# A change to a kernel

A Trainium2 kernel in raw Bass. Each change is traced through the code before it is run; then its result is given, and at the end why.

## The inputs

From the reference program:

~~~python
D_MODEL = 1024
BATCH = 1
SEQ = 512
DEPTH = 1
N_META = 16
EPS = 1e-6
DA_HEADS = 4
DA_HEAD_DIM = 64
DA_V_DIM = 2 * DA_HEAD_DIM
DA_WIDTH = DA_HEADS * DA_V_DIM
ROPE_THETA = 500000.0
ROPE_DIM = DA_HEAD_DIM // 4
Q_BLOCK = 128
GLA_HEADS = 4
GLA_DK = 64
GLA_DV = 128
GLA_WIDTH = GLA_HEADS * GLA_DV
GLA_GATE_RANK = 16
GLA_TAU = 16.0
GLA_CHUNK = 64
MIX_WIDTH = DA_WIDTH + GLA_WIDTH
IN_SIZES = (DA_HEADS * 2 * DA_HEAD_DIM, DA_HEADS * 2 * DA_HEAD_DIM, DA_WIDTH, GLA_HEADS * GLA_DK, GLA_HEADS * GLA_DK, GLA_WIDTH, GLA_WIDTH, GLA_GATE_RANK, GLA_GATE_RANK)
IN_WIDTH = sum(IN_SIZES)
PEER_HEADS = 8
PEER_NKEYS = 128
PEER_EXPERTS = PEER_NKEYS * PEER_NKEYS
PEER_KEY_DIM = 128
PEER_TOPK = 16
PEER_BLOCK = 256
POOL_WINDOWS = (2, 4, 8, 16)
POOL_GROUPS = len(POOL_WINDOWS)
POOL_WIDTH = D_MODEL
POOL_GROUP = POOL_WIDTH // POOL_GROUPS
SGU_CHUNK = 128
SGU_WIDTH = D_MODEL
SGU_HEADS = 8
SGU_HEAD_DIM = SGU_WIDTH // SGU_HEADS
N_BRANCHES = 2
D_FF = 2816
CONV_WIDTH = 3
def setup_inputs(seed=0):
    out = dict(first_inputs(seed))
    for name, value in second_inputs(seed + 1).items():
        if name != "x":
            out[name + "_2"] = value
    return out
def setup_inputs(seed=0):
    import zlib
    import numpy as np
    out = dict(_drawn_inputs(seed))
    spreads = {}
    factors = {'da_subln_w': 9.078,
     'gla_gate_b_f': 2.71,
     'gla_gate_b_b': 2.886,
     'gla_norm_w': 12.014,
     'final_norm_w': 7.257,
     'pool_scale_2': 8.485,
     'sgu_norm_2': 30.489,
     'b_spatial_2': 10.177,
     'conv_b_2': 4.41,
     'ple_norm_2': 200.0,
     'ln2_w': 12.604,
     'ffn_norm_2': 3.987}
    for name, (base, spread) in spreads.items():
        noise = np.random.default_rng([zlib.crc32(name.encode()), seed]).standard_normal(out[name].shape)
        drawn = base * np.exp(spread * noise) if base else spread * noise
        out[name] = jnp.asarray(drawn.astype(out[name].dtype))
    for name, factor in factors.items():
        out[name] = (out[name] * factor).astype(out[name].dtype)
    return out
~~~

## The kernel

This version passes the check below. Parts that the changes do not touch are left out, as marked.

~~~python
from contextlib import ExitStack
import concourse.bass as bass
import numpy as np
from concourse import mybir
P = 128
D = 1024
KC = D // P
T = 512
TT = T // P
M = 16
TM = T + M
HEADS = 4
DH = 64
ROPE = 8
LEVELS = (1, 2, 4, 8, 16, 32, 64, 128, 256)
NLEV = len(LEVELS)
SMALL = [s for s in LEVELS if s < P]
PH = 8
# ... lines 19 to 25 left out
WS = 64.0
GS = 16.0
ISW = 1.0 / WS
SLOTS = 4
N_Q, N_K, N_V, N_GV, N_GQ, N_GK, N_GR = 0, 4, 8, 12, 16, 18, 20
N_WO = 24
N_PQ = 32
# ... lines 33 to 90 left out
def build(nc, io, out):
# ... lines 92 to 94 left out
    with ctx:
        def sem(name):
            return ctx.enter_context(nc.semaphore(name))
        WORDS = 53200
        arena = ctx.enter_context(nc.sbuf_tensor("arena", [P, WORDS], f32))
        psum = ctx.enter_context(nc.psum_tensor("psum", [P, 8 * 512], f32))
# ... lines 101 to 111 left out
        def bank(b, n=512, off=0):
            return psum[:, b * 512 + off:b * 512 + off + n]
# ... lines 114 to 119 left out
        strip8 = base.take(P + 120)
# ... lines 121 to 127 left out
        small = base.take(64)
        ring = base.at
        wraw = v3(base.take(SLOTS * D), SLOTS)
# ... lines 131 to 134 left out
        xh = v3(base.take(KC * TM, f16), KC)
        xl = v3(base.take(KC * TM, f16), KC)
# ... lines 137 to 150 left out
        rtmp = v3(r.take(2 * T), 2)
        gv = v3(r.take(5 * T), 5)
        gq = v3(r.take(HEADS * T), HEADS)
        gk = v3(r.take(HEADS * TM), HEADS)
        sgr = v3(r.take(HEADS * T), HEADS)
        z32 = Region(r.at).take(TM)
        gT = v3(arena[:, r.at:r.at + 5 * T], 5)
# ... lines 158 to 162 left out
        gstd = v3(r.take(2 * P), 2)
        assert r.at <= FREE + HEADS * (T + TM)
        r = Region(ring)
        kt8, qt8 = (r.take((NLEV - 1) * T) for _ in range(2))
# ... lines 167 to 175 left out
        gTh, gTl = (v3(r.take(5 * T, f16), 5) for _ in range(2))
# ... lines 177 to 179 left out
        A = [v3(a[:, 0:TT * T], TT) for a in A_at]
# ... lines 181 to 275 left out
        slab_in = [sem(f"slab_in{i}") for i in range(SLOTS)]
        high_cut, low_cut, slab_done = sem("high_cut"), sem("low_cut"), sem("slab_done")
# ... lines 278 to 280 left out
        wz_cut = sem("wz_cut")
        dve_step, act_step, pool_step = sem("dve_step"), sem("act_step"), sem("pool_step")
        def slot(n):
            return n % SLOTS
# ... lines 285 to 307 left out
        class Norm:
# ... lines 309 to 324 left out
            def act(self, act, meanwhile=lambda: None):
                act.wait_ge(ss_done, self.i + 1)
                nc.scalar.activation(self.std, bank(self.b, TM if self.meta else P), ACT.Sqrt, bias=EPSC,
                                     scale=1.0 / D).then_inc(std_done, 1)
# ... lines 329 to 367 left out
            def dve(self, dve, dst=None, done=None):
# ... lines 369 to 376 left out
                for c in range(KC + 1):
# ... lines 378 to 383 left out
                    if c and self.cut:
                        dve.wait_ge(xh_done, self.nth * KC + c)
                        nc.vector.tensor_tensor(xl[:, c - 1, 0:self.cols], self.sq[:, c - 1, 0:self.cols],
                                                xh[:, c - 1, 0:self.cols], ALU.subtract).then_inc(xl_done, 1)
            def wait_cut(self, pe, c=KC - 1):
                pe.wait_ge(xl_done, self.nth * KC + c + 1)
# ... lines 390 to 396 stand in the diff
        zs = small[:, 12:16]
        rzs = small[:, 16:24]
        vss = small[:, 24:32]
        vrs = small[:, 32:40]
        PSC = small[:, 56:64]
# ... lines 402 to 405 left out
        def cut_high(act, g, s):
            act.wait_ge(slab_in[s], g * 16 + 16)
            wait(act, slab_done, g * SLOTS + (s + 1 - SLOTS))
            nc.scalar.activation(wh[:, s, :], wraw[:, s, :], ACT.Copy, scale=WS).then_inc(high_cut, 1)
        def cut_high_scaled(act, g, s):
            act.wait_ge(slab_in[s], g * 16 + 16)
            wait(act, slab_done, g * SLOTS + (s + 1 - SLOTS))
            nc.scalar.activation(wh[:, s, :], wraw[:, s, :], ACT.Copy, scale=WS).then_inc(slab_read, 1)
            act.wait_ge(slab_read, g * SLOTS + (s + 1 - LOW_POOL))
            nc.scalar.activation(wraw[:, s, :], wraw[:, s, :], ACT.Copy, scale=WS).then_inc(high_cut, 1)
        def cut_low(dve, g, s):
            dve.wait_ge(high_cut, g * SLOTS + (s + 1))
            nc.vector.scalar_tensor_tensor(out=wl[:, s, :], in0=wraw[:, s, :], scalar=WS, in1=wh[:, s, :],
                                           op0=ALU.mult, op1=ALU.subtract).then_inc(low_cut, 1)
        def cut_low_scaled(pool, g, s):
            pool.wait_ge(high_cut, g * SLOTS + (s + 1))
            nc.gpsimd.tensor_tensor(wl[:, s, :], wraw[:, s, :], wh[:, s, :], ALU.subtract).then_inc(low_cut, 1)
# ... lines 423 to 425 left out
            def upto(self, n):
                while self.n <= min(n, N_END - 1):
                    self.cut(self.eng, self.n // SLOTS, slot(self.n))
                    self.n += 1
# ... lines 430 to 432 left out
        def parts(ps, a_h, a_l, b_h, b_l, first, last):
            nc.tensor.matmul(ps, a_h, b_h, start=first, stop=False)
            nc.tensor.matmul(ps, a_h, b_l, start=False, stop=False)
            return nc.tensor.matmul(ps, a_l, b_h, start=False, stop=last)
        def chunk_pair(pe, n, banks, norm):
            for i in range(2):
                pe.wait_ge(low_cut, n + i + 1)
            for c in range(KC):
                norm.wait_cut(pe, c)
                for i in range(2):
                    last = parts(banks[i], *wslab(slot(n + i), c), xh[:, c, 0:T], xl[:, c, 0:T], c == 0, c == KC - 1)
                    if c == KC - 1:
# ... lines 445 to 452 stand in the diff
            sh = xh if sh is None else sh
            slo = xl if slo is None else slo
            pe.wait_ge(low_cut, n + 1)
            for c in range(kc) if half is None else range(half * kc // 2, (half + 1) * kc // 2):
                if norm is not None:
                    norm.wait_cut(pe, c)
                a = wslab(sl, c)
                last = parts(ps, *a, sh[:, c, 0:cols], slo[:, c, 0:cols], c == 0, c == kc - 1)
                if meta is not None:
                    last = parts(meta, *a, sh[:, c, T:TM], slo[:, c, T:TM], c == 0, c == kc - 1)
            if half != 0:
                last.then_inc(slab_done, 1)
        proj_out = sem("proj_out")
        rope_in, rope_mul, rope_out = sem("rope_in"), sem("rope_mul"), sem("rope_out")
        values_out = sem("values_out")
        z_done, z_out, gate_mm, gate_act, gate_out = (
            sem("z_done"), sem("z_out"), sem("gate_mm"), sem("gate_act"), sem("gate_out"))
        gate_cut = sem("gate_cut")
        sig_out, silu_out = sem("sig_out"), sem("silu_out")
# ... lines 472 to 475 left out
        osq_out, oss_done, ostd_out, oinv_out, oinv_spread, mixl_out = (
            sem("osq_out"), sem("oss_done"), sem("ostd_out"), sem("oinv_out"), sem("oinv_spread"),
            sem("mixl_out"))
        e_in, e_exp, kt_out, qt_out, lev_done, lev_out, lev_copied = (
            sem("e_in"), sem("e_exp"), sem("kt_out"), sem("qt_out"), sem("lev_done"),
            sem("lev_out"), sem("lev_copied"))
        em_in, em_exp, ktm_out, wide_done, wide_out, gav_done, gav_out = (
            sem("em_in"), sem("em_exp"), sem("ktm_out"), sem("wide_done"), sem("wide_out"), sem("gav_done"),
            sem("gav_out"))
        res_out = sem("res_out")
        NL = len(LEVELS)
        NS = len(SMALL)
        META = NL
        LEVEL_ORDER = (NS - 1, *range(NS - 1), NS, NS + 1)
# ... lines 490 to 495 stand in the diff
        def step(h, li):
            return h * NSTEP + STEPS.index(li)
        keys_in, pq_out, s_done, s_out, head_done, gsub_out, gexp_out = (
# ... lines 499 to 531 left out
        def expo(n, rows=P):
# ... lines 533 to 535 left out
        def need_level_free(eng, h, li):
            if li <= NS:
                eng.wait_ge(lev_done, (h - 1) * len(UNITS) + UNITS.index(li) + 1)
            else:
                eng.wait_ge(wide_done, h)
        def decayed(eng, do, h, li, src, dst, side, done):
            s = LEVELS[li]
            e = E[nth(h, li) % len(E)]
            eng.wait_ge(e_exp, step(h, li) + 1)
            if h >= 1:
                need_level_free(eng, h, li)
            for half in range(2):
                rows = slice(DH * half, DH * (half + 1))
                sd = side ^ half
                do.tensor_tensor(blocks(dst[li][rows, :], s, sd), blocks(src[rows, h, 0:T], s, sd),
                                 blocks(e[rows, :], s, sd), ALU.mult).then_inc(done, 1)
        block = ctx.enter_context(nc.Block())
        @block.sync
        def _(sp):
            sp.dma_start(X[:, :, T:TM], io["metaT"]).then_inc(meta_in, 16)
            for i in range(XL):
                c = slice(i * KC // XL, (i + 1) * KC // XL)
                sp.dma_start(X[:, c, 0:T], io["xT"][:, c, :]).then_inc(x_in[i], 16)
                if i == 0:
                    sp.dma_start(ones, io["ones"]).then_inc(ones_in, 16)
            sp.dma_start(vec, io["vec"]).then_inc(vecs_in, 16)
            for s in range(SLOTS):
                sp.dma_start(wraw[:, s, :], io["w"][s]).then_inc(slab_in[s], 16)
            for dst, name in ((ident, "ident"), (iota, "iota"), (perm, "perm"), (masks, "masks"), (ropec, "ropec"),
                              (ropes, "ropes"), (icnt, "icnt"), (io16, "io16"), (w2[0:DH], "w2"), (wz, "wz"), (strip, "strip"),
                              (steps, "steps"), (strip8, "strip8")):
                sp.dma_start(dst, io[name]).then_inc(consts_in, 16)
            def slabs(lo, hi):
                with sp.Fori(lo // SLOTS, hi // SLOTS) as g:
                    for s in range(SLOTS):
                        sp.wait_ge(low_cut, g * SLOTS + (s + 1 - SLOTS))
# ... lines 572 to 579 stand in the diff
            sp.wait_ge(g_done, GT * OCT * 2)
            for s in range(SLOTS):
                n = N_U + TAIL_AT // SLOTS * SLOTS + 2 * SLOTS + s
                sp.wait_ge(low_cut, n + 1 - SLOTS)
                sp.dma_start(wraw[:, s, :], io["w"][n]).then_inc(slab_in[s], 16)
            for s in range(GRP):
                sp.dma_start(vraw[:, s, :], io["v"][NK - GRP + s]).then_inc(vslab_in[s], 16)
            sp.wait_ge(g_stored[0], (GD + 1) // 2 * 16)
            sp.wait_ge(g_stored[1], GD // 2 * 16)
            def load_group(g, par, first=False):
                wait(sp, gated_out, (g - 1) * GRP)
# ... lines 591 to 595 left out
                for s in range(GRP):
                    sp.wait_ge(vlow_cut, g * GRP + (s + 1 - GRP))
                    sp.dma_start(vraw[:, s, :], io["v"][bass.ds(at + s, 1)].rearrange(
                        "a p n -> p (a n)")).then_inc(vslab_in[s], 16)
                    if not isinstance(g, int) or g > 1:
                        sp.wait_ge(gated_out, g * GRP + (s + 1 - GRP))
                    sp.wait_ge(act_stored[s], (g - 1) * 16 + 16)
# ... lines 603 to 625 left out
        def _(pe):
# ... lines 627 to 655 left out
            for part in range(2):
# ... lines 657 to 660 left out
                for g in range(4):
                    n = N_V + 4 * part + g
                    pe.wait_ge(low_cut, n + 1)
                    for c in range(2):
                        w_h, w_l = wslab(slot(n), c, 512)
                        for t in range(5):
                            cols = slice(t * P, (t + 1) * P) if t < TT else slice(T, TM)
                            b = value_bank(part, t)
                            if part == 1 and g + c == 0 and t >= 3:
                                pe.wait_ge(values_out, t - 2)
                            last = parts(psum[0:P if t < TT else M, b * 512:(b + 1) * 512],
# ... lines 672 to 695 stand in the diff
                        b = 4 + t if t < TT else 3
# ... lines 697 to 702 stand in the diff
                    u = 2 * turn + c
                    if u >= 2:
                        pe.wait_ge(exp_done, u - 1)
                    rows = slice(DH * c, DH * (c + 1))
                    a = q[rows, h, t * P:(t + 1) * P]
                    nc.tensor.matmul(bank(2 * c), a, k[rows, h, 0:T], start=True, stop=True)
                    nc.tensor.matmul(bank(2 * c + 1, M), a, k[rows, h, T:TM], start=True,
                                     stop=True).then_inc(score_done, 1)
# ... lines 711 to 716 stand in the diff
                    nc.tensor.transpose(bank(4 + par, P, j * P), pa[:, par, j * P:(j + 1) * P], ident)
                if turn >= 1:
                    pe.wait_ge(turn_out, turn)
                nc.tensor.transpose(psum[0:M, 6 * 512 + par * P:6 * 512 + (par + 1) * P],
                                    pa[:, par, T:TM], ident).then_inc(turn_done, 1)
            def mix_values(turn):
                h, t = divmod(turn, TT)
                pe.wait_ge(turn_out, turn + 1)
                if t == 0 and h >= 1:
                    pe.wait_ge(av_out, h)
                cols, qs = slice(h * P, (h + 1) * P), slice(t * P, (t + 1) * P)
                for j in range(TT):
# ... lines 729 to 742 stand in the diff
                h, li = divmod(n, NSTEP)[0], STEPS[n % NSTEP]
                if n >= 2:
                    pe.wait_ge(e_exp, n - 1)
                every = steps[:, NS + 2, :]
                for t in range(TT):
# ... lines 748 to 756 left out
                    rows = DH if li == META else P
# ... lines 758 to 764 left out
            pe.wait_ge(gate_cut, 1 + TT)
            for h in range(HEADS):
                cols = slice(h * P, h * P + DH)
                ps = bank(2, M, h * M)[0:DH]
                nc.tensor.matmul(ps, gTh[0:M, TT, cols], steps[0:M, NS, 0:M], start=True, stop=False)
                last = nc.tensor.matmul(ps, gTl[0:M, TT, cols], steps[0:M, NS, 0:M], start=False, stop=True)
            last.then_inc(em_in, 1)
            mix_values(HEADS * TT - 1)
            pe.wait_ge(turn_out, HEADS * TT)
# ... lines 774 to 788 stand in the diff
                    for t in range(TT):
                        g = h * TT + t
                        last = nc.tensor.matmul(bank(h, P, t * P), ident[:, 8 * g:8 * g + 1].to_broadcast([P, P]),
                                                gstd[:, k, :], start=True, stop=True)
                    last.then_inc(oinv_spread, 1)
            def head_values(h, j):
                if j == 0:
# ... lines 796 to 798 left out
                    if h >= 1:
                        pe.wait_ge(gav_out, h)
# ... lines 801 to 806 left out
            for h in range(HEADS):
                for i, li in enumerate(UNITS):
                    u = h * len(UNITS) + i
                    b = 4 + u % 2
                    if u >= 2:
                        ph, pi = divmod(u - 2, len(UNITS))
                        if UNITS[pi] in MASKED:
                            pe.wait_ge(lev_out, ph * len(MASKED) + MASKED.index(UNITS[pi]) + 1)
                        else:
                            pe.wait_ge(lev_copied, 3 * ph + (1 if UNITS[pi] == NS - 1 else 3))
# ... lines 817 to 829 left out
                    last.then_inc(lev_done, 1)
# ... lines 831 to 849 left out
                                     QT[NL - 1][:, off:off + 256], start=True, stop=True)
                pe.wait_ge(ktm_out, h + 2)
                nc.tensor.matmul(psum[0:M, 2 * 512:3 * 512], KTm[0:DH, h, :], QTm[0:DH, :], start=True,
# ... lines 853 to 868 stand in the diff
            for n in range(N_WO, N_PQ):
                i = n - N_WO
                if i >= 4:
                    pe.wait_ge(res_out, i - 3)
                chunk(pe, n, slot(n), bank(4 + n % 4), norm=Mixed() if i == 0 else None, half=1 if i < 4 else None)
# ... lines 874 to 985 left out
            for n in range(N_WP, N_SV):
                g = n - N_WP
                pe.wait_ge(low_cut, n + 1)
# ... lines 989 to 995 left out
                last.then_inc(slab_done, 1)
            for half in range(2):
                if half == 1:
                    pe.wait_ge(y_cut, KC)
                for g in range(4):
                    n = N_SV + 4 * half + g
                    pe.wait_ge(low_cut, n + 1)
                    for c in range(2):
                        w_h, w_l = wslab(slot(n), c, 512)
                        for t in range(TT):
                            cols = slice(t * P, (t + 1) * P)
                            last = parts(bank(4 * (1 - half) + t), xh[:, 2 * g + c, cols], xl[:, 2 * g + c, cols],
                                         w_h, w_l, g == 0 and c == 0, g == 3 and c == 1)
# ... lines 1009 to 1015 stand in the diff
                    last = nc.tensor.matmul(bank(6 + h % 2, P, t * P),
                                            V2[:, 2 * t + h // 4, h % 4 * P:(h % 4 + 1) * P],
# ... lines 1018 to 1110 left out
        def _(act):
            chain = Chain(act, act_step)
            cuts = Cuts(act, cut_high)
            act.wait_ge(pool_step, 1)
# ... lines 1115 to 1124 left out
            for n in range(N_Q, N_V):
                cuts.upto(n + 3)
                act.wait_ge(slab_done, n + 1)
                if n < N_K:
                    nc.scalar.activation(q[:, n, :], bank(n % 4), ACT.Copy, scale=ISW / 8).then_inc(rope_in, 1)
                else:
                    nc.scalar.activation(k[:, n - N_K, T:TM], bank(4 + n % 2, M), ACT.Copy, scale=ISW)
                    nc.scalar.activation(k[:, n - N_K, 0:T], bank(n % 4), ACT.Copy, scale=ISW).then_inc(rope_in, 1)
            act.wait_ge(consts_in, 208)
            nc.scalar.activation(wzh.rearrange("p a b -> p (a b)"), wz, ACT.Copy, scale=WS).then_inc(wz_cut, 1)
            for part in range(2):
                cuts.upto(N_V + 4 * part + 7)
                act.wait_ge(slab_done, N_V + 4 * part + 4)
                dst = (dv, gv)[part]
                for t in range(5):
                    rows = P if t < TT else M
# ... lines 1141 to 1147 stand in the diff
                    rows = slice(DH * c, DH * (c + 1))
# ... lines 1149 to 1181 stand in the diff
            for t in tiles_in:
# ... lines 1183 to 1191 stand in the diff
                if turn >= TT:
                    act.wait_ge(av_done, turn - TT + 1)
                nc.scalar.activation(aT[:, 0:TT, t * P:(t + 1) * P], v3(bank(4 + par), TT), ACT.Copy)
                nc.scalar.activation(aT[0:M, TT, t * P:(t + 1) * P],
                                     psum[0:M, 6 * 512 + par * P:6 * 512 + (par + 1) * P],
                                     ACT.Copy).then_inc(turn_out, 1)
            def head_out(h):
                act.wait_ge(av_done, TT * (h + 1))
                nc.scalar.activation(otmp[:, h, :], bank(7), ACT.Copy).then_inc(av_out, 1)
            for turn in range(HEADS * TT):
                for c in range(2):
                    u = 2 * turn + c
                    act.wait_ge(max_done, u + 1)
                    if turn >= 2:
                        act.wait_ge(diff_done, turn - 1)
# ... lines 1207 to 1223 stand in the diff
                                 scale=1.0 / (16 * GS)).then_inc(em_exp, 1)
            head_out(HEADS - 1)
            def step_exp(n):
                h, li = divmod(n, NSTEP)[0], STEPS[n % NSTEP]
                act.wait_ge(e_in, n + 1)
                if li == META:
                    if h >= 1:
                        act.wait_ge(wide_done, h)
                    dst = Em[0:DH, :]
# ... lines 1233 to 1235 left out
                        act.wait_ge(kt_out, 2 * (u - len(E) + 1))
                        act.wait_ge(qt_out, 2 * (u - len(E) + 1))
                    dst = E[u % len(E)]
# ... lines 1239 to 1250 stand in the diff
                act.wait_ge(gav_done, h + 1)
                if h == 0:
                    act.wait_ge(mixl_out, 1)
                nc.scalar.activation(otmp[:, h, :], bank(3), ACT.Copy).then_inc(gav_out, 1)
            def near_copy(h):
                u = h * len(UNITS)
                act.wait_ge(lev_done, u + 1)
                if h >= 2:
                    act.wait_ge(gav_done, h - 1)
                nc.scalar.activation(Adiag[h % 2], v3(bank(4 + u % 2), TT), ACT.Copy).then_inc(lev_copied, 1)
            def pair_copy(h):
                u = (h + 1) * len(UNITS) - 1
                act.wait_ge(lev_done, u + 1)
                src = v3(bank(4 + u % 2), TT)
                for odd in range(2):
                    nc.scalar.activation(pairs(h % 2, odd), src[:, odd::2, :], ACT.Copy).then_inc(lev_copied, 1)
            def wide_copy(h):
                act.wait_ge(wide_done, h + 1)
                for half in range(2):
                    off = T // 2 if half == 0 else 0
                    nc.scalar.activation(A[h % 2][:, 2 * half:2 * half + 2, off:off + 256], v3(bank(half), 2),
                                         ACT.Copy).then_inc(wide_out, 1)
                nc.scalar.activation(Am[h % 2][0:M, :], psum[0:M, 2 * 512:3 * 512], ACT.Copy).then_inc(wide_out, 1)
            for n in range(1, HEADS * NSTEP + 3):
                h, p = divmod(n, NSTEP)
                if n < HEADS * NSTEP:
# ... lines 1277 to 1282 stand in the diff
                    near_copy(h)
                if n == 2:
                    head_squares(0, aT)
                if n == 4:
# ... lines 1287 to 1296 stand in the diff
                cuts.upto(n + 3)
                act.wait_ge(res_out, n - N_WO + 1)
                n2.square(n - N_WO)
            n2.act(act)
            def query_out(m, n, side):
                act.wait_ge(slab_done, n + 1)
                wait(act, s_done, m - 1)
                nc.scalar.activation(pq[:, side, :], bank(side), ACT.Copy, scale=ISW).then_inc(pq_out, 1)
            def scores_out(m, head, hp, side):
                act.wait_ge(s_done, m + 1)
                wait(act, head_done, head - 1)
                nc.scalar.activation(s_[hp][:, side, :], bank(2 + side), ACT.Copy).then_inc(s_out, 1)
# ... lines 1309 to 1315 left out
            def early_gelu(e, n, x, b, k, buf=act_p, before=act_p):
                if 0 < e <= SPILLED:
                    store_early(e - 1, (x - 1) % 4, before)
                act.wait_ge(slab_done, n + 1)
                if e < NK:
                    wait(act, act_stored[x], k * 16)
                nc.scalar.activation(buf[:, x, :], bank(b, ND), ACT.Gelu, scale=ISW).then_inc(gelu_out, 1)
# ... lines 1323 to 1413 left out
            for n in range(N_POOL, N_WP):
# ... lines 1415 to 1418 left out
                nc.scalar.activation(zp[c % 2][:, 16:16 + T], bank(n % 4), ACT.Copy,
                                     scale=ISW).then_inc(zpool_out, 1)
# ... lines 1421 to 1430 left out
            for half in range(2):
                cuts.upto(N_SV + 4 * half + 7)
                act.wait_ge(slab_done, N_SV + 4 * half + 4)
                for t in range(TT):
                    nc.scalar.activation(V2[:, 2 * t + half, :], bank(4 * (1 - half) + t), ACT.Gelu,
                                         scale=ISW).then_inc(v_out, 1)
# ... lines 1437 to 1441 left out
            nc.scalar.activation(vrs[:, 0:TT], vss[:, 0:TT], ACT.Sqrt, bias=EPSC,
                                 scale=1.0 / D).then_inc(vstd_out, 1)
# ... lines 1444 to 1448 left out
            for n in range(N_GA, N_WO2):
# ... lines 1450 to 1452 left out
                if i % 2 == 0:
                    act.wait_ge(slab_done, n + 1)
                    wait(act, branch_out, b - 1)
                    nc.scalar.activation(gat[:, b % 2, :], bank(n % 4), ACT.Sigmoid,
                                         scale=ISW).then_inc(gsig_out, 1)
# ... lines 1458 to 1464 left out
            def up_turn(i):
                for pair in range(2):
                    for side in range(2):
# ... lines 1468 to 1471 left out
                        nc.scalar.activation(upb[s][:, 2:2 + T], bank(s), ACT.Copy,
                                             scale=ISW).then_inc(up_out, 1)
# ... lines 1474 to 1506 left out
            for n in range(N_PG, N_END):
# ... lines 1508 to 1513 left out
                nc.scalar.activation(pgs[:, c, :], bank(2 + c % 4), ACT.Sigmoid,
                                     scale=ISW).then_inc(psig_out, 1)
# ... lines 1516 to 1520 left out
        def _(dve):
# ... lines 1522 to 1538 left out
            def rope(n):
# ... lines 1540 to 1554 left out
                if m is not None:
                    a = nc.vector.tensor_tensor(m, m, rtmp[:, 1, 0:M], ALU.add)
                dchain.link(a)
            for n in range(N_Q, N_V):
                cuts.upto(n + 3)
                if n >= 1:
                    rope(n - 1)
            rope(N_V - 1)
            dve.wait_ge(wz_cut, 1)
# ... lines 1564 to 1581 stand in the diff
                decayed(dve, nc.vector, h, li, gq, QT, 1, qt_out)
            def scores_max(turn):
                for c in range(2):
                    u = 2 * turn + c
                    dve.wait_ge(score_done, u + 1)
                    nc.vector.tensor_reduce(nmx[:, u % 4:u % 4 + 1], psum[:, 2 * c * 512:2 * c * 512 + TM],
                                            AX.X, ALU.max, negate=True).then_inc(max_done, 1)
            def difference(turn):
# ... lines 1590 to 1596 left out
                if turn >= 2:
                    dve.wait_ge(turn_done, turn - 1)
                nc.vector.scalar_tensor_tensor(out=pa[:, par, :], in0=pr[:, 2 * par, :],
# ... lines 1600 to 1608 stand in the diff
                nc.vector.reciprocal(gstd[:, k, :], gstd[:, k, :]).then_inc(oinv_out, 1)
            def head_norm(k, w, h):
                dve.wait_ge(oinv_spread, k * HEADS + h + 1)
# ... lines 1612 to 1614 left out
                if k:
                    dchain.link(nc.vector.tensor_tensor(o, o, sgr[:, h, :], ALU.mult))
# ... lines 1617 to 1620 left out
            def level_out(h, li):
                u = h * len(UNITS) + UNITS.index(li)
                dve.wait_ge(lev_done, u + 1)
# ... lines 1624 to 1629 left out
            nc.vector.tensor_tensor(KTm[0:DH], gk[0:DH, :, T:TM], v3(Emm, HEADS)[0:DH], ALU.mult).then_inc(ktm_out, 1)
            dve.wait_ge(pool_step, 3)
            for h in range(HEADS):
                for p, li in enumerate(STEPS):
                    if li == META:
                        dve.wait_ge(e_exp, step(h, li) + 1)
# ... lines 1636 to 1959 left out
            nc.vector.tensor_tensor(ptl, prw, pth, ALU.subtract).then_inc(p_cut, 1)
            cuts.upto(N_PP + 2)
            dve.wait_ge(slab_done, N_PP)
# ... lines 1963 to 1975 left out
                                        ALU.add).then_inc(ple_out, 1)
            Norm("final2", 0).dve(dve, dst=yout, done=y_out)
        @block.gpsimd
# ... lines 1979 to 1998 stand in the diff
            Norm("ln2", 3).add_squares(pool)
            pool.wait_ge(low_cut, LOW_POOL)
            def own_fetch(k):
# ... lines 2002 to 2006 left out
                if k == PICKS + ROWS_G:
                    pool.wait_ge(slab_done, N_POOL)
# ... lines 2009 to 2058 left out
def tables():
# ... lines 2060 to 2078 left out
        before = (i[:, None] > i[None]) & (i[:, None] <= first[None])
# ... lines 2080 to 2083 left out
    return {
# ... lines 2085 to 2088 left out
        "strip8": np.tile(((np.arange(P + 120) // 8) == 15).astype(np.float32), (P, 1)), "steps": steps, "io16": np.tile(np.arange(16, dtype=np.float32), (P, 1)),
    }
def layout(a):
# ... lines 2092 to 2095 left out
    def rows(w):
# ... lines 2097 to 2108 left out
    heads = lambda x: x.reshape(PH, -1, P, D)
    queries = np.concatenate([heads(chunks(f["peer_w_q"][0])), heads(u[:WOVEN])], 1).reshape(-1, P, D)
    parts = [chunks(dq), chunks(dk), rows(dvw), rows(gvw), chunks(gqw), chunks(gkw), chunks(grw),
# ... lines 2112 to 2127 left out
    for at, half, side, z in ((0, 0, "f", zf), (32, 1, "b", zb)):
# ... lines 2129 to 2141 left out
def kernel(**inputs):
# ... lines 2143 to 2146 left out
    io = {n: nc.dram_tensor(f"in_{n}", v.shape, mybir.dt.from_np(v.dtype), kind="ExternalInput").ap()
# ... lines 2148 to 2153 left out
~~~

## The check

Each version is built for the chip and then run in the instruction-level simulator with its race detector on. The run must end, and the outputs must be finite and agree with the reference within bounds. A version can fail by a data race, a semaphore race, a deadlock, NaN or inf, wrong values, a read of memory that it has not written, or a refusal by the build. The simulator fills memory that was never written with NaN and refuses most reads of bytes that still belong to an earlier tile.

## Change 1, to the kernel above

~~~diff
--- before.py
+++ after.py
@@ -390,7 +390,6 @@
         EPSC = small[:, 0:1]
         NLAM = small[:, 1:2]
         SUBW = small[:, 2:3]
-        GSC = small[:, 40:41]
         LAMP = small[:, 4:6]
         LAME = small[:, 6:8]
         nmx = small[:, 8:12]
@@ -445,8 +444,6 @@
                         last.then_inc(slab_done, 1)
         def value_bank(part, t):
             return (5 * part + t) % 8
-        G_BANKS = {N_GQ: 2, N_GQ + 1: 3, N_GK: 4, N_GK + 1: 0}
-        G_META = {N_GK: 1, N_GK + 1: 5}
         def wslab(sl, c, n=P):
             return wh[:, sl, c * n:(c + 1) * n], wl[:, sl, c * n:(c + 1) * n]
         def chunk(pe, n, sl, ps, sh=None, slo=None, kc=KC, meta=None, norm=None, half=None, cols=T):
@@ -490,6 +487,7 @@
         STEPS = (*LEVEL_ORDER[:5], META, *LEVEL_ORDER[5:])
         NSTEP = len(STEPS)
         UNITS = (NS - 1, -1, *range(NS - 1), NS)
+        SUM_BANKS = (0, 6)
         MASKED = [li for li in UNITS if li not in (NS - 1, NS)]
         def nth(h, li):
             return h * NL + LEVEL_ORDER.index(li)
@@ -572,8 +570,10 @@
                         sp.dma_start(wraw[:, s, :], io["w"][bass.ds(g * SLOTS + s, 1)].rearrange(
                             "a p n -> p (a n)")).then_inc(slab_in[s], 16)
             slabs(SLOTS, N_WO)
-            sp.wait_ge(wide_done, HEADS)
-            slabs(N_WO, N_PQ + SLOTS)
+            for s in range(SLOTS):
+                sp.wait_ge(lev_done, (HEADS - 1) * len(UNITS) + 1 + max(UNITS.index(2 * s), UNITS.index(2 * s + 1)))
+                sp.dma_start(wraw[:, s, :], io["w"][N_WO + s]).then_inc(slab_in[s], 16)
+            slabs(N_WO + SLOTS, N_PQ + SLOTS)
             sp.wait_ge(res_out, KC)
             sp.dma_start(keysT, io["keysT"]).then_inc(keys_in, 16)
             slabs(N_PQ + SLOTS, N_U + TAIL_AT // SLOTS * SLOTS + 2 * SLOTS)
@@ -672,24 +672,21 @@
                                          xh[:, 2 * g + c, cols], xl[:, 2 * g + c, cols], w_h, w_l,
                                          g == 0 and c == 0, g == 3 and c == 1)
                     last.then_inc(slab_done, 1)
+            pe.wait_ge(wz_cut, 2)
             pe.wait_ge(values_out, 5)
-            for n in range(N_GQ, N_GR):
-                if n == N_GK:
-                    pe.wait_ge(values_out, 10)
-                chunk(pe, n, slot(n), bank(G_BANKS[n]), meta=bank(G_META[n], M) if n >= N_GK else None)
-            pe.wait_ge(wz_cut, 2)
             for c in range(KC):
                 a = wzh[:, c, :], wzl[:, c, :]
-                parts(psum[0:DH, 6 * 512:7 * 512], *a, xh[:, c, 0:T], xl[:, c, 0:T], c == 0, c == KC - 1)
-                last = parts(psum[0:DH, 7 * 512:7 * 512 + M], *a, xh[:, c, T:TM], xl[:, c, T:TM], c == 0,
+                parts(psum[0:DH, 2 * 512:3 * 512], *a, xh[:, c, 0:T], xl[:, c, 0:T], c == 0, c == KC - 1)
+                last = parts(psum[0:DH, 3 * 512:3 * 512 + M], *a, xh[:, c, T:TM], xl[:, c, T:TM], c == 0,
                              c == KC - 1)
             last.then_inc(z_done, 1)
-            pe.wait_ge(proj_out, 4)
-            for n in range(N_GR, N_WO):
-                if n == N_WO - 1:
-                    pe.wait_ge(gate_out, 1)
-                chunk(pe, n, slot(n), bank(n % 4))
-                if n == N_GR:
+            pe.wait_ge(values_out, 10)
+            for n in range(N_GQ, N_GR):
+                i = n - N_GQ
+                if i >= 2:
+                    pe.wait_ge(proj_out, i - 1)
+                chunk(pe, n, slot(n), bank((0, 1, 2, 1)[i]), meta=bank(0, M, (i - 2) * M) if n >= N_GK else None)
+                if i == 0:
                     pe.wait_ge(z_out, 3)
                     for t in (TT, *range(TT)):
                         rows, cols = (P, slice(t * P, (t + 1) * P)) if t < TT else (M, slice(T, TM))
@@ -697,6 +694,9 @@
                         nc.tensor.matmul(psum[0:rows, b * 512:(b + 1) * 512], z32[0:DH, cols],
                                          w2[0:DH].rearrange("p h d -> p (h d)"), start=True,
                                          stop=True).then_inc(gate_mm, 1)
+            for n in range(N_GR, N_WO):
+                pe.wait_ge(gate_out, 1 + (n - N_GR + 1))
+                chunk(pe, n, slot(n), bank(4 + n - N_GR))
             def scores(turn):
                 h, t = divmod(turn, TT)
                 for c in range(2):
@@ -711,6 +711,8 @@
             def turn_over(turn):
                 par = turn % 2
                 pe.wait_ge(diff_done, turn + 1)
+                if turn == 0:
+                    pe.wait_ge(silu_out, HEADS)
                 if turn >= 2:
                     pe.wait_ge(turn_out, turn - 1)
                 for j in range(TT):
@@ -729,14 +731,15 @@
                     nc.tensor.matmul(bank(7, P, t * P), dv[:, j, cols], aT[:, j, qs], start=j == 0, stop=False)
                 nc.tensor.matmul(bank(7, P, t * P), dv[0:M, TT, cols], aT[0:M, TT, qs], start=False,
                                  stop=True).then_inc(av_done, 1)
-            pe.wait_ge(silu_out, HEADS)
-            pe.wait_ge(gate_out, 1 + TT)
+            pe.wait_ge(proj_out, 4)
             for turn in range(HEADS * TT):
                 scores(turn)
-                if turn >= 1:
-                    turn_over(turn - 1)
+                if turn >= 3:
+                    mix_values(turn - 3)
                 if turn >= 2:
-                    mix_values(turn - 2)
+                    turn_over(turn - 2)
+            mix_values(HEADS * TT - 3)
+            turn_over(HEADS * TT - 2)
             turn_over(HEADS * TT - 1)
             mix_values(HEADS * TT - 2)
             def exponents(n):
@@ -774,15 +777,16 @@
             exponents(0)
             pe.wait_ge(av_out, HEADS)
             exponents(1)
-            def head_sums(k, sqs):
-                for h in range(HEADS):
+            def head_sums(k, sqs, heads=range(HEADS)):
+                for h in heads:
                     pe.wait_ge(osq_out, k * HEADS + h + 1)
                     for t in range(TT):
                         g = h * TT + t
-                        last = nc.tensor.matmul(bank(0, P), strip8[:, 120 - 8 * g:120 - 8 * g + P],
+                        last = nc.tensor.matmul(bank(SUM_BANKS[k], P), strip8[:, 120 - 8 * g:120 - 8 * g + P],
                                                 sqs[:, h, t * P:(t + 1) * P], start=g == 0,
                                                 stop=g == HEADS * TT - 1)
-                last.then_inc(oss_done, 1)
+                if h == HEADS - 1:
+                    last.then_inc(oss_done, 1)
             def head_spread(k):
                 pe.wait_ge(oinv_out, k + 1)
                 for h in range(HEADS):
@@ -853,16 +857,18 @@
                                  stop=True).then_inc(wide_done, 1)
                 if step(h, NS + 1) + 2 < HEADS * NSTEP:
                     exponents(step(h, NS + 1) + 2)
+            pe.wait_ge(e_exp, HEADS * NSTEP)
+            head_sums(1, A[0], range(HEADS - 1))
             for j in range(TT + 1):
                 head_values(HEADS - 1, j)
-            pe.wait_ge(gav_out, HEADS)
-            head_sums(1, A[0])
             class Mixed:
                 def wait_cut(self, pe, c):
                     pe.wait_ge(mixl_out, max(1, c - HEADS + 2))
             n2 = Norm("ln2", 3)
             pe.wait_ge(mixl_out, 1)
             for i in range(4):
+                if i == 1:
+                    head_sums(1, A[0], (HEADS - 1,))
                 if i == 2:
                     head_spread(1)
                 chunk(pe, N_WO + i, slot(N_WO + i), bank(4 + i), half=0)
@@ -1009,7 +1015,7 @@
                     last.then_inc(slab_done, 1)
             def mix_tokens(h):
                 if h == 0:
-                    pe.wait_ge(pool_step, 3 + (1 + TT) + 1)
+                    pe.wait_ge(pool_step, 3 + 1)
                     pe.wait_ge(v_normed, TT)
                 wait(pe, mix_read, h - 1)
                 for t in range(TT):
@@ -1141,7 +1147,14 @@
                     b = value_bank(part, t)
                     nc.scalar.activation(dst[0:rows, t, :], psum[0:rows, b * 512:(b + 1) * 512], ACT.Copy,
                                          scale=ISW).then_inc(values_out, 1)
-            for n in range(N_GQ, N_GR):
+            act.wait_ge(z_done, 1)
+            act.wait_ge(pool_step, 2)
+            nc.scalar.activation(z32[0:M, 0:T], psum[0:M, 2 * 512:3 * 512], ACT.Copy, scale=ISW).then_inc(z_out, 1)
+            nc.scalar.activation(z32[32:32 + M, 1:T], psum[32:32 + M, 2 * 512:3 * 512 - 1], ACT.Copy,
+                                 scale=ISW).then_inc(z_out, 1)
+            nc.scalar.activation(z32[0:M, T:TM], psum[0:M, 3 * 512:3 * 512 + M], ACT.Copy,
+                                 scale=ISW).then_inc(z_out, 1)
+            def gated_out_of(n):
                 cuts.upto(n + 3)
                 act.wait_ge(slab_done, n + 1)
                 for c in range(2):
@@ -1149,33 +1162,21 @@
                     for half in range(2):
                         d = slice(DH * half, DH * (half + 1))
                         if n < N_GK:
-                            last = nc.scalar.activation(gq[d, 2 * (n - N_GQ) + c, :],
-                                                        bank(G_BANKS[n])[rows], ACT.Copy,
+                            last = nc.scalar.activation(gq[d, 2 * (n - N_GQ) + c, :], bank(n - N_GQ)[rows], ACT.Copy,
                                                         scale=ISW / 8)
                         else:
-                            h = 2 * (n - N_GK) + c
-                            nc.scalar.activation(gk[d, h, T:TM],
-                                                 bank(G_META[n], M)[rows],
-                                                 ACT.Copy, scale=ISW)
-                            last = nc.scalar.activation(gk[d, h, 0:T],
-                                                        bank(G_BANKS[n])[rows], ACT.Copy,
-                                                        scale=ISW)
-                last.then_inc(proj_out, 1)
-            act.wait_ge(z_done, 1)
-            act.wait_ge(pool_step, 2)
-            nc.scalar.activation(z32[0:M, 0:T], psum[0:M, 6 * 512:7 * 512], ACT.Copy, scale=ISW).then_inc(z_out, 1)
-            nc.scalar.activation(z32[32:32 + M, 1:T], psum[32:32 + M, 6 * 512:7 * 512 - 1], ACT.Copy,
-                                 scale=ISW).then_inc(z_out, 1)
-            nc.scalar.activation(z32[0:M, T:TM], psum[0:M, 7 * 512:7 * 512 + M], ACT.Copy,
-                                 scale=ISW).then_inc(z_out, 1)
-            cuts.upto(N_WO - 1)
+                            last = nc.scalar.activation(gk[d, 2 * (n - N_GK) + c, 0:T], bank(2 - (n - N_GK))[rows],
+                                                        ACT.Copy, scale=ISW)
+                return last
             def gate_tile(t):
                 return (P, bank(4 + t)) if t < TT else (M, psum[0:M, 3 * 512:4 * 512])
             tiles_in = (TT, *range(TT))
+            gated_out_of(N_GQ).then_inc(proj_out, 1)
             for i, t in enumerate(tiles_in):
                 rows, x = gate_tile(t)
                 act.wait_ge(gate_mm, i + 1)
                 chain.link(nc.scalar.activation(gtmp[0:rows, t, :], x, ACT.Abs))
+            gated_out_of(N_GQ + 1).then_inc(proj_out, 1)
             for t in tiles_in:
                 rows, _ = gate_tile(t)
                 chain.link(nc.scalar.activation(gtmp[0:rows, t, :], gtmp[0:rows, t, :], ACT.Exp, scale=-1.0))
@@ -1183,9 +1184,22 @@
                 rows, _ = gate_tile(t)
                 nc.scalar.activation(gtmp[0:rows, t, :], gtmp[0:rows, t, :], ACT.Ln,
                                      bias=one[0:rows]).then_inc(gate_act, 1)
+            gated_out_of(N_GK).then_inc(proj_out, 1)
+            for i, t in enumerate(tiles_in):
+                rows, _ = gate_tile(t)
+                act.wait_ge(gate_out, i + 1)
+                nc.scalar.activation(gTh[0:rows, t, :], gT[0:rows, t, :], ACT.Copy, scale=GS).then_inc(gate_act, 1)
+            gated_out_of(N_GK + 1)
+            for h in range(HEADS):
+                for half in range(2):
+                    last = nc.scalar.activation(gk[DH * half:DH * (half + 1), h, T:TM],
+                                                bank(0, M, h // 2 * M)[DH * (h % 2):DH * (h % 2 + 1)], ACT.Copy,
+                                                scale=ISW)
+            last.then_inc(proj_out, 1)
+            cuts.upto(N_WO - 1)
             for n in range(N_GR, N_WO):
                 act.wait_ge(slab_done, n + 1)
-                nc.scalar.activation(sgr[:, n - N_GR, :], bank(n % 4), ACT.Sigmoid, scale=ISW).then_inc(sig_out, 1)
+                nc.scalar.activation(sgr[:, n - N_GR, :], bank(4 + n - N_GR), ACT.Sigmoid, scale=ISW).then_inc(sig_out, 1)
             def turn_copy(turn):
                 par, t = turn % 2, turn % TT
                 act.wait_ge(turn_done, turn + 1)
@@ -1207,17 +1221,13 @@
                     nc.scalar.activation(pr[:, u % 4, :], psum[:, 2 * c * 512:2 * c * 512 + TM], ACT.Exp,
                                          bias=nmx[:, u % 4:u % 4 + 1],
                                          accum_out=zs[:, u % 4:u % 4 + 1]).then_inc(exp_done, 1)
-                if turn >= 1:
-                    turn_copy(turn - 1)
-                    if turn > TT and turn % TT == 1:
-                        if turn == TT + 1:
+                if turn >= 2:
+                    turn_copy(turn - 2)
+                    if turn > TT and turn % TT == 2:
+                        if turn == TT + 2:
                             act.wait_ge(gate_cut, 1 + TT)
                         head_out(turn // TT - 1)
-                if turn <= TT:
-                    t = tiles_in[turn]
-                    rows = P if t < TT else M
-                    act.wait_ge(gate_out, turn + 1)
-                    nc.scalar.activation(gTh[0:rows, t, :], gT[0:rows, t, :], ACT.Copy, scale=GS).then_inc(gate_act, 1)
+            turn_copy(HEADS * TT - 2)
             turn_copy(HEADS * TT - 1)
             act.wait_ge(em_in, 1)
             nc.scalar.activation(Emm[0:DH, :], bank(2, HEADS * M)[0:DH], ACT.Exp,
@@ -1239,12 +1249,12 @@
                 nc.scalar.activation(dst, expo(n, DH if li == META else P), ACT.Exp,
                                      scale=1.0 / (16 * GS)).then_inc(e_exp, 1)
             step_exp(0)
-            def head_squares(k, sqs):
-                for h in range(HEADS):
+            def head_squares(k, sqs, heads=range(HEADS)):
+                for h in heads:
                     nc.scalar.activation(sqs[:, h, :], otmp[:, h, :], ACT.Square).then_inc(osq_out, 1)
             def head_roots(k):
                 act.wait_ge(oss_done, k + 1)
-                nc.scalar.activation(gstd[:, k, :], bank(0, P), ACT.Sqrt, bias=EPSC,
+                nc.scalar.activation(gstd[:, k, :], bank(SUM_BANKS[k], P), ACT.Sqrt, bias=EPSC,
                                      scale=1.0 / P).then_inc(ostd_out, 1)
             act.wait_ge(av_out, HEADS)
             def values_out_(h):
@@ -1277,6 +1287,8 @@
                     step_exp(n)
                 if p == 0:
                     pair_copy(h - 1)
+                    if h == HEADS:
+                        cuts.upto(N_WO + 1)
                 if p == 1 and h >= 1:
                     wide_copy(h - 1)
                 if p == 2 and h < HEADS:
@@ -1287,10 +1299,13 @@
                     head_roots(0)
                 if p == 8 and 1 <= h < HEADS:
                     values_out_(h - 1)
+                    if h == HEADS - 1:
+                        act.wait_ge(gav_out, HEADS - 1)
+                        head_squares(1, A[0], range(HEADS - 1))
             cuts.upto(N_WO + 3)
             values_out_(HEADS - 1)
             act.wait_ge(gav_out, HEADS)
-            head_squares(1, A[0])
+            head_squares(1, A[0], (HEADS - 1,))
             head_roots(1)
             n2 = Norm("ln2", 3)
             for n in range(N_WO, N_PQ):
@@ -1564,18 +1579,22 @@
             nc.vector.scalar_tensor_tensor(out=wzl.rearrange("p a b -> p (a b)"), in0=wz, scalar=WS,
                                            in1=wzh.rearrange("p a b -> p (a b)"), op0=ALU.mult,
                                            op1=ALU.subtract).then_inc(wz_cut, 1)
-            cuts.upto(N_V + 11)
-            for n in range(N_GQ, N_GR):
-                cuts.upto(n + 3)
-            cuts.upto(N_WO - 1)
+            cuts.upto(N_GQ + 4)
             for i, t in enumerate((TT, *range(TT))):
                 rows, x = (P, bank(4 + t)) if t < TT else (M, psum[0:M, 3 * 512:4 * 512])
                 dve.wait_ge(gate_act, i + 1)
                 nc.vector.scalar_tensor_tensor(out=gT[0:rows, t, :], in0=x, scalar=0.0, in1=gtmp[0:rows, t, :],
                                                op0=ALU.min, op1=ALU.subtract).then_inc(gate_out, 1)
+            cuts.upto(N_GK + 3)
+            for i, t in enumerate((TT, *range(TT))):
+                rows = P if t < TT else M
+                dve.wait_ge(gate_act, 1 + TT + i + 1)
+                nc.vector.scalar_tensor_tensor(out=gTl[0:rows, t, :], in0=gT[0:rows, t, :], scalar=GS,
+                                               in1=gTh[0:rows, t, :], op0=ALU.mult, op1=ALU.subtract).then_inc(gate_cut, 1)
+            cuts.upto(N_WO - 1)
             for n in range(N_GR, N_WO):
                 dve.wait_ge(sig_out, n - N_GR + 1)
-                nc.vector.scalar_tensor_tensor(out=sgr[:, n - N_GR, :], in0=bank(n % 4), scalar=ISW,
+                nc.vector.scalar_tensor_tensor(out=sgr[:, n - N_GR, :], in0=bank(4 + n - N_GR), scalar=ISW,
                                                in1=sgr[:, n - N_GR, :], op0=ALU.mult,
                                                op1=ALU.mult).then_inc(silu_out, 1)
             def queries(h, li):
@@ -1600,9 +1619,9 @@
                                                scalar=rz_[:, 0:1], in1=pr[:, 2 * par + 1, :],
                                                op0=ALU.mult, op1=ALU.add).then_inc(diff_done, 1)
             for turn in range(HEADS * TT):
+                scores_max(turn)
                 if turn >= 1:
                     difference(turn - 1)
-                scores_max(turn)
             difference(HEADS * TT - 1)
             def head_inverse(k):
                 dve.wait_ge(ostd_out, k + 1)
@@ -1979,20 +1998,16 @@
         def _(pool):
             nc.gpsimd.memset(EPSC, EPS).then_inc(pool_step, 1)
             nc.gpsimd.memset(z32[0:DH], 1.0).then_inc(pool_step, 1)
-            pool.wait_ge(slab_done, N_WO)
-            nc.gpsimd.memset(GSC, GS)
+            pool.wait_ge(wz_cut, 2)
+            nc.gpsimd.memset(rtmp, 0.0)
+            pool.wait_ge(low_cut, N_WO)
             nc.gpsimd.memset(kt8, 0.0)
-            nc.gpsimd.memset(qt8, 0.0)
-            nc.gpsimd.memset(rtmp, 0.0).then_inc(pool_step, 1)
-            pool.wait_ge(pool_step, 3)
-            for i, t in enumerate((TT, *range(TT))):
-                rows = P if t < TT else M
-                pool.wait_ge(gate_act, 1 + TT + i + 1)
-                nc.gpsimd.tensor_tensor(gT[0:rows, t, :], gT[0:rows, t, :], GSC[0:rows].to_broadcast([rows, T]),
-                                        ALU.mult).then_inc(pool_step, 1)
-                pool.wait_ge(pool_step, 4 + i)
-                nc.gpsimd.tensor_tensor(gTl[0:rows, t, :], gT[0:rows, t, :], gTh[0:rows, t, :],
-                                        ALU.subtract).then_inc(gate_cut, 1)
+            for n in range(N_GR, N_WO):
+                pool.wait_ge(slab_done, n + 1)
+                for part in range(2):
+                    at = part * SLOTS * D // 2 + slot(n) * D // 2
+                    last = nc.gpsimd.memset(qt8[:, at:at + D // 2], 0.0)
+            last.then_inc(pool_step, 1)
             for h in range(HEADS):
                 for li in LEVEL_ORDER:
                     decayed(pool, nc.gpsimd, h, li, gk, KT, 0, kt_out)
~~~

### Trace

1. The diff in order:
 - `GSC`, `G_BANKS` and `G_META` go. `SUM_BANKS = (0, 6)` arrives.
 - sync: the `wide_done` wait becomes four loads of slabs 24..27 gated by `lev_done`.
 - PE: z moves before slab 16, in banks 2 and 3. Slabs 16..19 use banks 0, 1, 2, 1, with meta in bank 0. Gate matmuls follow slab 16. Slabs 20..23 use banks 4..7 behind `gate_out`.
 - PE turns: `turn_over` lags by 2, `mix_values` by 3. The `silu_out` wait moves into `turn_over(0)`.
 - PE: `head_sums` takes a head list and uses bank 6 for k=1, split around `head_values(3)` and chunk 24.
 - `mix_tokens` waits `pool_step` 4.
 - ACT: z copies first, `gated_out_of`, `gTh` copies before slabs 20..23 finish, turn copies lag 2, early cuts of 24 and 25, early squares.
 - DVE: `gTl` moves here from pool. `scores_max` goes before `difference`.
 - Pool: memsets regrouped, one `pool_step` increment, the wait on `pool_step` 3 dropped.

2. z banks. `value_bank` gives part 0 banks 0..4 and part 1 banks 5, 6, 7, 0, 1. `pe.wait_ge(values_out, 5)` frees 2 and 3, and `values_out` 10 stands before bank 0 is written. The gate matmuls write banks 3..7 after `z_out` 3, so bank 3's z meta has been copied.

3. Slabs 16..19. Slab 18 puts meta in bank 0 and waits `proj_out` 1, the release of bank 0. Slab 19 writes bank 1 after `proj_out` 2. Its `start` clears bank 0's written bits, not the data, as the Trainium skill states under PSUM. The first meta group at columns 0..15 is finished, so it survives. The ACT read uses `bank(0, M, h // 2 * M)`, which matches `(i - 2) * M`.

4. Slabs 20..23. The gate order is 4, 0, 1, 2, 3. Slab 20 in bank 4 waits `gate_out` 2 (tile 0 read), and slab 23 in bank 7 waits 5. These banks are free at each write.

5. Could the cuts deadlock? DVE `cuts.upto(20)` needs `high_cut` 21, issued in `gated_out_of(17)` after the Abs loop. Abs needs `gate_mm` 5, which needs slab 16 and `z_out`. Slab 20's load needs `low_cut` 17. Next, DVE `upto(21)` needs `gated_out_of(18)`, whose `slab_done` 19 needs `low_cut` 19, already reached. `gated_out_of(19)` needs `slab_done` 20 and `low_cut` 20, also reached. Slabs 22 and 23 follow the same way. It runs through.

6. Turns. PE turn 0 is only `scores(0)`. Turn 2 runs `turn_over(0)`, needing `diff_done` 1, given in DVE trip 1. At turn 6, `mix_values(3)` raises `av_done` to 4 and `turn_over(4)` follows. ACT trip 6 does `turn_copy(4)`, then `head_out(0)`. PE turn 7 runs `mix_values(4)` on `av_out` 1. The end is mix 13, over 14, over 15, mix 14, then mix 15. `turn_over(15)` needs `turn_out` 15, from `turn_copy(14)` after the ACT loop. `pa[par]` is still guarded by `turn_done`, and `pr` and `zs` by `diff_done`. Every trip is supplied.

7. Ring reuse. `kt8` takes 8*512 = 4096 words at `ring`, the size of `wraw`, so slot s covers levels 2s and 2s+1. UNITS is (6, -1, 0..5, 7). Slot 0 waits `lev_done` 31 and slot 3 waits 36, after the last reads of those levels. The ACT cuts of 24 and 25 follow `pair_copy(3)`, which waits 36. Those accesses are ordered.

8. Pool memsets. `kt8` is cleared after `low_cut` 24, when `wraw` has no reader left. If `wh` and `wl` follow `wraw`, each slot is 512 words and the two `at` offsets of `qt8` match them, behind `slab_done` n+1. `rtmp` waits `wz_cut` 2, after the last rope. `decayed` on pool then overwrites `KT` without a semaphore after the memset. Each Q7 core owns its 16 partitions in both instructions and takes its own share in order, and nothing here reads another core's partitions. DVE waits `pool_step` 3. Whether the detector demands a semaphore for this write after write is not stated; some risk remains.

9. Bank 6 for k=1. `e_exp` 40 precedes the first sum. Chunk 24 goes to bank 4, head 3's sum comes before chunk 25 in bank 5, and chunk 26 in bank 6 comes after `head_spread(1)`, whose `oinv_out` 2 follows the Sqrt read. The squares in `A[0]` start after `gav_done` 3, and head 3 uses `A[1]`. `oss_done` 2 now needs `low_cut` 25. Whether DVE cuts slab 24 before `head_inverse(1)` is in left-out lines.

10. When is `gTh` written now, and what lies there? The old writes sat in turns 0 to 4, the first after `max_done` 2. That followed PE's `silu_out` wait, so slabs 16..23 had finished. The old pool write of `gTl` followed `slab_done` 24. Now ACT writes `gTh` after `gate_out` i+1 and DVE writes `gTl` after its cut of slab 21. Neither waits for a slab beyond 19. PE slabs 19..23 meanwhile read `xh[:, c, 0:T]` and `xl`.

11. Placement. `gTh, gTl` are `r.take(5 * T, f16)`, printed after `kt8` and `qt8`; where `r` stands by then depends on lines 167-175, left out. `xh` and `xl` come from `base` after `wraw` (4096 words) and what lines 131-134 take. With `wh` and `wl` at 2048 words each, `xh` begins at ring+8192 and the pair spans 2*2112 = 4224 words. `gTh` and `gTl` need 2560. They avoid the pair only if the unseen lines place them outside it. Yet the old code wrote them while `q`, `k`, `dv` and `pr` were live, and the arena is 53200 words, 207.8 KiB, close to the usable 208. The dead `xh`/`xl` space is the natural home. The left-out lines decide the exact offset.

12. If they overlap, ACT's write of `gTh` for tile 4 (after `gate_out` 1) is unordered with slab 20's reads, which wait only `gate_out` 2 and `low_cut` 21, and with slab 19's reads. The DVE write of `gTl` has no closing wait either. A detector would report this before any wrong value shows.

13. Weighing: banks, turn counts and ring reloads close on printed waits. The early `gTh`/`gTl` writes are the one place where an old ordering against all projection reads vanished with no wait in its stead. The pool write after write and the DVE cut order are lesser doubts. The forecast is a data race on `xh`/`xl`, held with moderate confidence because the offsets are not printed.

Verdict before the run: it fails with a data race (chance of passing: 46 in 100).

### Result

The version failed with a data race.

~~~text
RaceCondition: Single-core race (core 0)
WRITE(arena) without proper synchronization with prior op WRITE(arena) which is Pool instruction #8, but this WRITE is only synchronized with Pool instructions through #6.
Prior Instruction I-17432 :  PL Memset wait:S[low_cut]>=24 out=[dt.float32@arena_set+3926:[[53200, 128], [1, 4096]]] mode=Const constant=0 
Current Instruction I-17446 :  PL TensorTensor wait:S[e_exp]>=1 out=[dt.float32@arena_set+6998:[[53200, 64], [128, 4], [1, 64]]] in=[dt.float32@arena_set+38646:[[53200, 64], [128, 4], [1, 64]], dt.float32@arena_set+13174:[[53200, 64], [128, 4], [1, 64]]] op=AluOpType.mult  update:S[kt_out]++1
~~~

## Trying a fix

Step 8 names this write after write: Pool memset of `kt8`, Pool instruction 8 at word 3926, then level 6 at 3926 + 6 * 512 = 6998. Its core argument fails for rows from 64, counted from there. The dropped `pool_step` 3 wait must return after the increment.

~~~diff
--- before.py
+++ after.py
@@ -2009,4 +2009,5 @@
                     last = nc.gpsimd.memset(qt8[:, at:at + D // 2], 0.0)
             last.then_inc(pool_step, 1)
+            pool.wait_ge(pool_step, 3)
             for h in range(HEADS):
                 for li in LEVEL_ORDER:
~~~

The two early memsets give `pool_step` 2 and the last `qt8` memset gives 3, so the wait can be met and covers the earlier `kt8` and `rtmp` memsets in queue order. No count changes. The message comes at `e_exp` 1, so everything after it is untested: the ring reload, bank 6, and the order of the cut of slab 24 and `head_inverse(1)` in left-out lines. That last one is the main risk. Chance of passing: 85 in 100.

The patched version passed the check.

The run confirms that the wait orders the clears before `decayed`, and that no second fault shows in the simulator; the patched version was not run on a chip. The doubt about `head_inverse(1)`, which the forecast rested on left-out lines, did not come true. The patch cures the fault: each core takes its shares in order, so the last memset's increment covers all the clears. It takes back only the dropping of that wait; the rest of the change stands.

## Why change 1 failed

Before the change, Pool's own `pool.wait_ge(pool_step, 3)` after the last memset supplied it. DVE's wait on the same count does not hold Pool, and nothing in the chain up to `e_exp` 1 waits for it.

The reported pair starts at partition 0 on both sides, so each core meets its own bytes there. It is the following `half` 1 write in which cores 0 to 3 write partitions 64..127, which cores 4 to 7 cleared. A lagging clear could erase keys on a chip. The long gap makes that improbable, but nothing excludes it; not run.

The trace in hindsight. The forecast of a data race came true by a wrong cause. Steps 10 to 13 chose `gTh`/`gTl` over `xh`/`xl`, resting on left-out offsets. The patched version keeps those lines and passes, which settles that doubt in the simulator.

Step 8 looked at the real pair and let it go. Its words "Each Q7 core owns its 16 partitions in both instructions" are false for `half` 1.

Step 13 looks for a lost ordering only "against all projection reads". The dropped `pool_step` wait is a lost ordering of another kind, also with no wait in its stead, and its pair is the one reported. The forecast of a race on `xh`/`xl` in step 13 is false, and so is ranking the pool write after write among the "lesser doubts". The message also answers step 8's open question: the detector does demand a semaphore for this write after write.

The pass also settles, in the simulator, step 9's doubt about the cut order before `head_inverse(1)`.

To carry over. When a change drops Pool's wait on its own semaphore, find the next Pool instruction on the bytes that the wait covered. The detector refuses such a pair of writes, even where both start at partition 0, unless a wait or an explicit drain orders the second after the completion of the first. On a chip the start partitions matter: in a write that starts at partition 64, each byte falls to another Q7 core than in a clear of the same bytes that starts at 0.
